# A change to a kernel

A Trainium2 kernel in raw Bass. Each change is traced through the code before it is run; then its result is given, and at the end why.

## The inputs

From the reference program:

~~~python
D_MODEL = 1024
BATCH = 1
SEQ = 512
DEPTH = 2
GRID_W = 64
CTX_LEN = 256
GROUP_W = D_MODEL // 4
D_MIX = 4 * GROUP_W
NA_HEADS = 4
NA_HD = GROUP_W // NA_HEADS
NA_KH = 8
NA_KW = 16
MLA_HEADS = 4
MLA_NOPE = 64
MLA_ROPE = 32
MLA_V = GROUP_W // MLA_HEADS
MLA_Q_RANK = 256
MLA_KV_RANK = 128
DIFF_HEADS = 4
DIFF_V = GROUP_W // DIFF_HEADS
DIFF_QK = DIFF_V // 2
SSD_D_INNER = GROUP_W
SSD_HD = 64
SSD_HEADS = SSD_D_INNER // SSD_HD
SSD_GROUPS = 2
SSD_STATE = 128
SSD_CONV = 5
SSD_CHUNK = 64
SSD_XBC = SSD_D_INNER + 2 * SSD_GROUPS * SSD_STATE
NA_IN = 3 * NA_HEADS * NA_HD
MLA_IN = MLA_Q_RANK + MLA_KV_RANK + MLA_ROPE
DIFF_IN = 2 * DIFF_HEADS * 2 * DIFF_QK + DIFF_HEADS * DIFF_V
SSD_IN = SSD_D_INNER + SSD_XBC + 2 * SSD_HEADS
N_IN = NA_IN + MLA_IN + DIFF_IN + SSD_IN
SPLIT_AT = [NA_IN, NA_IN + MLA_IN, NA_IN + MLA_IN + DIFF_IN]
ROPE_DIM = 32
ROPE_BASE = 10000.0
Q_BLOCK = 128
MOE_GROUPS = 4
MOE_EPG = 4
MOE_EXPERTS = MOE_GROUPS * MOE_EPG
MOE_TOP_K = 2
~~~

The reference program's inputs, by name, type and shape:

~~~text
x: float32 [1, 512, 1024]
c: float32 [1, 1024]
ctx: float32 [1, 256, 1024]
c_ctx: float32 [1024]
w_mod: float32 [2, 1024, 6144]
b_mod: float32 [2, 6144]
g_mix: float32 [2, 1024]
w_in: float32 [2, 1024, 2984]
w_out: float32 [2, 1024, 1024]
na_g_q: float32 [2, 64]
na_g_k: float32 [2, 64]
na_rel_bias: float32 [2, 4, 15, 31]
mla_g_qa: float32 [2, 256]
mla_w_qb: float32 [2, 256, 384]
mla_g_kva: float32 [2, 128]
mla_w_kvb: float32 [2, 128, 512]
mla_g_q: float32 [2, 96]
mla_g_k: float32 [2, 96]
diff_g_q: float32 [2, 32]
diff_g_k: float32 [2, 32]
diff_lambda: float32 [2, 4, 32]
diff_g_sub: float32 [2, 64]
ssd_conv_w: float32 [2, 5, 768]
ssd_conv_b: float32 [2, 768]
ssd_dt_bias: float32 [2, 2, 4]
ssd_a_log: float32 [2, 2, 4]
ssd_d: float32 [2, 2, 4]
ssd_g_norm: float32 [2, 256]
g_ffn: float32 [2, 1024]
moe_w_group: float32 [2, 1024, 4]
moe_b_group: float32 [2, 4]
moe_w_expert: float32 [2, 1024, 16]
moe_b_expert: float32 [2, 16]
moe_w_gate: float32 [2, 16, 1024, 512]
moe_w_up: float32 [2, 16, 1024, 512]
moe_w_down: float32 [2, 16, 512, 1024]
~~~

## The kernel

This version passes the check below. Parts that the changes do not touch are left out, as marked.

~~~python
from contextlib import ExitStack
import math
import numpy as np
import concourse.bass as bass
from concourse import mybir
ALU = mybir.AluOpType
ACT = mybir.ActivationFunctionType
AX = mybir.AxisListType
F32 = mybir.dt.float32
I32 = mybir.dt.int32
P = 128
D = 1024
DC = D // P
LAYERS = 2
CTX = 256
SEQ = 512
N = CTX + SEQ
# ... lines 18 to 26 left out
DQK = 32
# ... lines 28 to 39 left out
EXP, EPG, GROUPS, FF = 16, 4, 4, 512
FC = FF // P
# ... lines 42 to 48 left out
NBMAX = 36
# ... lines 50 to 60 left out
SUB = 32
# ... lines 62 to 76 left out
A_B = 0
# ... lines 78 to 84 left out
A_F = A_E + E_W
F_XB, F_KM, F_KN = 0, 3072, 6144
ARENA = A_F + 9216
M_X = 0
M_GU = [A_B + DC * N, A_B + DC * N + 2 * DC * FF, A_F - 1048]
M_D = [M_GU[1] + 2 * DC * FF, M_GU[1] + 2 * DC * FF + FC * D]
# ... lines 91 to 118 left out
    for L in range(LAYERS):
# ... lines 120 to 134 left out
def bc(ap, *free):
    return bass.AP(ap.tensor, ap.offset, [list(ap.ap[0])] + [list(x) for x in free])
# ... lines 137 to 143 left out
def build(nc, io, out):
    st = ExitStack()
    with st:
        sems = {}
        def S(name):
            if name not in sems:
                sems[name] = st.enter_context(nc.semaphore(name))
            return sems[name]
# ... lines 152 to 170 left out
        slots = sb("slots", NBMAX, I32)
        slot1 = sb("slot1", 1, I32)
        tail_n = sb("tail_n", LAYERS, I32)
        PS = st.enter_context(nc.psum_tensor("ps", [P, 8, 512], F32))
        dram = {}
        for nm, shape, dt in (("f_rows", (N + 1, D), F32),
                              ("y_rows", (NBMAX * P, D), F32), ("v_rows", (SEQ, GW), F32)):
            dram[nm] = nc.dram_tensor(nm, shape, dt).ap()
        hT = hT_[:, :].rearrange("p (c n) -> p c n", c=DC)
        def ar(off, n):
            return X[:, off:off + n]
# ... lines 182 to 285 left out
        for L in range(LAYERS):
# ... lines 287 to 299 left out
        def slots_before(L, par):
            last = max(n for u, n in O_SLOT.items() if u < U0[L] + len(UN[L]))
            return (last + 2 - par) // 2
# ... lines 303 to 334 left out
        def od_evacs(L, par):
            last = max(s for u, s in O_SLOT.items() if u < U0[L] + len(UN[L]) and ALLU[u][0] == "dif")
            return (last + 2 - par) // 2
# ... lines 338 to 350 left out
        KTN = [[sum(1 for kind, _ in KT[L] if kind < q) for q in range(5)] for L in range(LAYERS)]
# ... lines 352 to 355 left out
        def kt_evs(L, kind, par):
            return (KT0[L] + KTN[L][kind] + 1 - par) // 2
# ... lines 358 to 361 left out
        for L in range(LAYERS):
# ... lines 363 to 365 left out
        for L, dd, t in SU:
            YU.append(YU[-1] + (1 if t in out_tiles(L) else 0))
        ITEMS = [rank_items(L)[0] for L in range(LAYERS)]
        NI = [len(it) for it in ITEMS]
        I0 = [0, NI[0]]
        SUBS = [[(k, q) for k, it in enumerate(ITEMS[L]) for q in range(it[2])] for L in range(LAYERS)]
        NS = [len(x) for x in SUBS]
        G0 = [0, NS[0]]
        def subs_through(L, r):
# ... lines 375 to 389 stand in the diff
            return k + 1 if q == max(n - 2, 0) and k + 1 < NI[L] else None
# ... lines 391 to 408 left out
        def ncol(L, kind, n=P):
# ... lines 410 to 418 left out
        wo_at = [A_E + c * D for c in range(3)] + [A_E + 4096 + c * D for c in range(3)] + [A_D, A_D + D]
# ... lines 420 to 437 left out
        ftok = ar(A_F, 2 * D).rearrange("p (b n) -> p b n", b=2)
        wr = ar(A_F + 2 * D + N, DC * 32).rearrange("p (k n) -> p k n", k=DC)
        RT = A_F + 4 * D
# ... lines 441 to 445 left out
        lgT = ar(A_F + 2 * D, N)
        oh_row = ar(A_F + 6 * D, TOPK * NT * P).rearrange("p (k t n) -> p k t n", k=TOPK, t=NT)
        oh_blk = ar(A_F + 6 * D + TOPK * NT * P, TOPK * NT * NBMAX).rearrange("p (k t n) -> p k t n", k=TOPK, t=NT)
# ... lines 449 to 451 left out
        def xg(par):
            return ar(M_X + par * D, D)
        def xT(par):
            return ar(M_X + 2 * D + par * D, D)
        def silu_g(g):
            return ar(M_X + 4 * D + (g % 2) * P, P)
        def hid_g(g):
            return ar(M_X + 4 * D + 2 * P + (g % 2) * P, P)
        def hidT_g(g):
            return ar(M_X + 4 * D + 4 * P + (g % 2) * P, P)
# ... lines 462 to 477 stand in the diff
            return ar(M_GU[0] + (2 * (i % 4) + k) * D, D)
        def sq_tile(i):
            return ar(M_GU[1] + (i % 2) * D, D).rearrange("p (c n) -> p c n", c=DC)
# ... lines 481 to 483 left out
        restok = ar(A_F, 4 * D).rearrange("p (b n) -> p b n", b=4)
        gate_sub = ar(M_X + 4 * D + 14 * P, 2 * P)
        gate_row = rows[:, 0:D]
        def y_pair(i, k):
            return ar(M_GU[1] + (2 * i + k) * D, D)
        def win_loads(L, j):
            n = [sum(1 if CH[q][0] == "x" else len(CH[q][3]) for q in range(top) if q % 2 == j % 2) for top in (NCH, j + 1)]
            return 16 * (n[0] * L + n[1])
        def win_done(L, j):
            if CH[j][0] == "x":
                return S("xp_ps"), XM * L + CH[j][1] + CH[j][2]
            return S("pj_ps"), PJ0[L] + sum(1 for q, _ in JOBS[L] if q <= j)
        def tail_range(eng, L):
            eng.wait_ge(S("blk_ready"), 2 * L + 2)
            n = [eng.value_load(tail_n[0:1, l2:l2 + 1], min_val=1, max_val=1 + N_OVER) for l2 in range(L + 1)]
# ... lines 499 to 503 left out
        def _(sp):
            sp.dma_start(K[:, :], io["consts"]).then_inc(S("tables_in"), 16)
            sp.dma_start(cols[:, :], io["cols"]).then_inc(S("tables_in"), 16)
            for t in range(NT):
                src = io["ctx"][0, t * P:(t + 1) * P, :] if t < CT else io["x"][0, (t - CT) * P:(t - CT + 1) * P, :]
                sp.dma_start(ar(A_B + t * D, D), src).then_inc(S(f"x_in{t // 2}"), 16)
# ... lines 510 to 539 left out
            for L in range(LAYERS):
                if L:
                    sp.wait_ge(S("gu_ps"), subs_through(0, EXP - 3))
                    for i in range(MOD_LATE, MOD_LATE + 2):
                        mod_load(i)
                    sp.wait_ge(S("gu_ps"), G0[1])
                    for i in range(MOD_LATE + 2, MOD_LATE + 4):
                        mod_load(i)
                    sp.wait_ge(S("dn_ps"), G0[1])
# ... lines 549 to 556 left out
                for j in range(2, NCH):
# ... lines 558 to 563 left out
                    if j == 5:
# ... lines 565 to 567 left out
                        sp.dma_start(dram["v_rows"].rearrange("(t p) d -> p t d", p=P), p[:, CT:, PNV:PNV + GW]).then_inc(S("vn_out"), 16)
                    if j == 6:
                        sp.wait_ge(S("vn_out"), 16 * (L + 1))
                        for t in range(CT, NT):
                            vr = dram["v_rows"]
                            src = bass.AP(vr.tensor, vr.offset + 16 * (t - CT) * GW, [[GW, 16], [GRID * GW, 8], [1, GW]])
# ... lines 574 to 577 left out
                if L == 0:
                    sp.wait_ge(S("zeros"), 1)
                    for par in range(2):
                        half = NBMAX // 2 * P
                        sp.dma_start(dram["y_rows"][par * half:(par + 1) * half, :]
                                     .rearrange("(p r) (a b) -> p (r a) b", p=P, b=128),
                                     bc(zt[:, :], (0, half // P * 8), (1, 128))).then_inc(S(f"y_out{par}"), 16)
                    sp.dma_start(dram["f_rows"][N:N + 1, :].rearrange("p (a b) -> p a b", b=128), bc(zt[0:1, :], (0, 8), (1, 128))).then_inc(S("f_zero"), 16)
                sp.wait_ge(S("var_f"), L + 1)
                wov = io["w_out"][L].rearrange("(k p) n -> p k n", p=P)
                for c0, c1 in ((0, 3), (3, 6), (6, 8)):
                    sp.dma_start(ar(wo_at[c0], (c1 - c0) * D).rearrange("p (k n) -> p k n", k=c1 - c0), wov[:, c0:c1, :]
# ... lines 590 to 600 left out
                wgv = io["moe_w_gu"][L].rearrange("e (k p) n -> e p k n", p=P)
                wdv = io["moe_w_down"][L].rearrange("e (k p) n -> e p k n", p=P)
                def expert_at(pos):
                    if pos < FIXED:
# ... lines 605 to 620 stand in the diff
                if L == 0:
                    sp.wait_ge(S("wmod_used"), 4 * (MOD_ROUTE - 1))
# ... lines 623 to 627 left out
                load_down(0)
                if L == 0:
                    load_down(1)
                    sp.wait_ge(S("wmod_used"), 4 * MOD_LATE)
                load_gate_up(1)
                if L:
                    load_down(1)
                sp.wait_ge(S("blk_ready"), 2 * L + 1)
                sp.wait_ge(S("wtok_ready"), L + 1)
# ... lines 637 to 654 stand in the diff
            for q in range(2):
                sp.wait_ge(S(f"f_out{q}"), 16 * (NT // 2 + NT - CT))
        @block.tensor
        def _(pe):
            pe.wait_ge(S("tables_in"), 32)
            for t in range(NT):
# ... lines 661 to 664 left out
                for c in range(DC):
                    last = pe.transpose(PS[:, 2 * (t % 2) + c // 4, (c % 4) * P:(c % 4 + 1) * P],
                                        ar(A_B + t * D + c * P, P), ident)
# ... lines 668 to 797 left out
            def attention(L):
                n, u0 = len(UN[L]), U0[L]
                for par in range(2):
                    pe.wait_ge(S(f"kt_ev{par}"), kt_evs(L, 2, par))
                def operands(u, k):
# ... lines 803 to 807 left out
                    lo = DQK * (2 * (h % 2) + k)
# ... lines 809 to 883 left out
                for i in range(n + 3):
                    u = u0 + i
                    nf = len(fills(u - 2)) if 0 <= i - 2 < n else 0
                    if long_unit(L, i):
# ... lines 888 to 890 left out
                        if i == 1:
                            for n_ in range(KTN[L][3], KTN[L][4]):
                                key_transposes(L, n_)
                            for par in range(2):
                                pe.wait_ge(S(f"kt_ev{par}"), kt_evs(L, 4, par))
# ... lines 896 to 966 left out
            def out_proj(L):
                for par in range(2):
                    pe.wait_ge(S(f"at_ev{par}"), slots_before(L, par))
                    pe.wait_ge(S(f"fin_ev{par}"), (FIN0[L] + len(FIN[L])) // 2)
# ... lines 971 to 1057 left out
                pe.matmul(PS[:, 5, NT * EXP:(NT + 1) * EXP], ones, r_pre[:, T, :], start=True, stop=True).then_inc(S("rank_ps"), 1)
            def experts(L):
# ... lines 1060 to 1074 stand in the diff
                    k, sub = SUBS[L][g]
                    r, part, _ = it[k]
                    if sub == 0:
# ... lines 1078 to 1092 stand in the diff
                def h_transpose(g):
                    pe.wait_ge(S("h_done"), g0 + g + 1)
                    if g >= 2:
                        pe.wait_ge(S("hT_ev"), g0 + g - 1)
                    pe.transpose(PS[:, 4 + 3 * (g % 2), 0:P], hid_g(g), ident).then_inc(S("ht_ps"), 1)
# ... lines 1098 to 1135 stand in the diff
                    for c in range(DC):
                        last = pe.transpose(PS[:, c // 4, (c % 4) * P:(c % 4 + 1) * P], xg(par)[:, c * P:(c + 1) * P], ident)
# ... lines 1138 to 1140 left out
                    pe.wait_ge(S("t_gu"), 16 * o + 16)
                    for bk, w in ((2, wg), (3, wu)):
                        for c in range(DC):
                            last = pe.matmul(PS[:, bk, :], xT(par)[:, c * P:(c + 1) * P], w[:, c, :], start=(c == 0),
# ... lines 1145 to 1147 left out
                    for c in range(FC):
                        last = pe.transpose(PS[:, 4, c * P:(c + 1) * P], t_hid[:, c * P:(c + 1) * P], ident)
# ... lines 1150 to 1156 stand in the diff
                                             wd[:, c, half * 512:(half + 1) * 512], start=(c == 0), stop=(c == FC - 1))
# ... lines 1158 to 1163 stand in the diff
                    if i > MOD_LATE:
                        mod_columns(i - 1)
# ... lines 1166 to 1193 left out
            for L in range(LAYERS):
# ... lines 1195 to 1205 left out
                route_and_rows(L)
                experts(L)
                if L == 0:
                    combine()
            for i, t in enumerate(out_tiles(1)):
                for c in range(DC):
                    last = pe.transpose(PS[:, 2 * i + c // 4, (c % 4) * P:(c % 4 + 1) * P], hT[:, c, t * P:(t + 1) * P], ident)
                last.then_inc(S("tok_ps"), 1)
        @block.scalar
        def _(act):
# ... lines 1216 to 1220 left out
            act.sem_inc(S("t_y"), 1)
            def tokens_in():
                for t in range(NT):
                    act.wait_ge(S(f"x_in{t // 2}"), 32)
                    act.activation(ar(A_RAW, D), ar(A_B + t * D, D), ACT.Square, accum_out=ss[:, t:t + 1]).then_inc(S("sq_x"), 1)
                    act.wait_ge(S("tok_ps"), t + 1)
                    act.activation(hT[:, 0:4, t * P:(t + 1) * P], PS[:, 2 * (t % 2), :].rearrange("p (c n) -> p c n", c=4),
                                   ACT.Copy).then_inc(S("tok_a"), 1)
# ... lines 1229 to 1287 left out
            def in_proj(L):
                act.wait_ge(S("pads_ready"), L + 1)
                for m in range(XM + 1):
                    if m < XM:
# ... lines 1292 to 1295 left out
                        act.activation(raw[:, m % 2, 2:2 + CTX], PS[:, b0, 0:CTX], ACT.Copy)
                        act.activation(raw[:, m % 2, 6 + CTX:6 + 512], PS[:, b0, CTX:512], ACT.Copy)
# ... lines 1298 to 1302 left out
                for k, (j, t) in enumerate(JOBS[L]):
# ... lines 1304 to 1310 left out
                    act.activation(dst, PS[:, 4 + k % 2, 0:w], ACT.Silu if late_z else ACT.Copy).then_inc(S("pj_ev"), 1)
# ... lines 1312 to 1315 left out
                    if XB_AT <= k < XB_AT + 2:
                        for t2 in range(3 * (k - XB_AT), 3 * (k - XB_AT) + 3):
                            act.wait_ge(S("xb_ps"), NT * L + t2 + 1)
                            act.activation(xB[:, t2, :], PS[:, 6 + t2 % 2, :], ACT.Copy).then_inc(S("xb_ev"), 1)
# ... lines 1320 to 1345 left out
            def latent_evac(L, o):
                t, part = o // 3, o % 3
                act.wait_ge(S("lat_ps"), MOPS * L + o + 1)
                if part == 0:
                    act.activation(cT(t), PS[:, 7, 0:384].rearrange("p (c n) -> p c n", c=3), ACT.Copy).then_inc(S("lat_ev"), 1)
                elif part == 1:
                    act.activation(p[:, t, PMQ:PMQ + 384], PS[:, 7, 0:384], ACT.Copy).then_inc(S("lat_ev"), 1)
# ... lines 1353 to 1412 left out
            def attention(L):
# ... lines 1414 to 1426 left out
                def fill_evac(u, q):
# ... lines 1428 to 1433 left out
                    ins = act.activation(dst, src.rearrange("p (c n) -> p c n", c=dst.shape[1]), ACT.Copy)
                    if not shared(u, q):
                        ins.then_inc(S(f"at_ev{s % 2}"), 1)
                def output(u):
# ... lines 1438 to 1442 left out
                    for dst, src, r in out_parts(u, o):
                        ins = act.activation(dst, src, ACT.Copy) if r is None else act.activation(dst, src, ACT.Copy, scale=r)
                    ins.then_inc(S(f"at_ev{s % 2}"), 1)
                for i in range(n + 3):
# ... lines 1447 to 1472 left out
                    if i == FIN_AT[L]:
                        for par in range(2):
                            act.wait_ge(S(f"at_ev{par}"), od_evacs(L, par))
# ... lines 1476 to 1480 left out
                for f in range(0, len(FIN[L]), 2):
                    act.wait_ge(S("fin_ps"), FIN0[L] + f + 1)
                    act.activation(fin_dst(L, f), PS[:, f, :].rearrange("p (t c n) -> p t c n", t=2, c=2), ACT.Copy
                                   ).then_inc(S("fin_ev0"), 1)
            def rows_and_route(L):
                n = OTN[L]
                for i in range(n):
# ... lines 1488 to 1490 left out
                    act.activation(ftok[:, i % 2, :], PS[:, 2 * (i % 2):2 * (i % 2) + 2, :].rearrange("p b n -> p (b n)"),
                                   ACT.Copy).then_inc(S("ftok_a"), 1)
                    act.wait_ge(S("ftok_a"), OT0[L] + i + 1)
                    t = out_tiles(L)[i]
                    act.dma_start(dram["f_rows"][t * P:(t + 1) * P, :], ftok[:, i % 2, :]).then_inc(S(f"f_out{i % 2}"), 16)
                if L == LAYERS - 1:
                    act.wait_ge(S("ftok_ps"), OT0[L] + OTN[L] + 1)
                    act.activation(gate_row, PS[:, 0:2, :].rearrange("p b n -> p (b n)"), ACT.Copy)
                    act.activation(gate_sub, PS[:, 2, 0:2 * P], ACT.Copy).then_inc(S("gates_ready"), 1)
# ... lines 1500 to 1502 left out
            def experts(L):
                g0, it = G0[L], ITEMS[L]
# ... lines 1505 to 1511 stand in the diff
                    if g >= 2:
                        act.wait_ge(S("h_done"), g0 + g - 1)
                    act.activation(silu_g(g), PS[:, 2 + g % 2, 0:P], ACT.Silu).then_inc(S("silu_done"), 1)
                def y_store(g):
                    k, sub = SUBS[L][g]
# ... lines 1517 to 1543 stand in the diff
                    act.activation(xT(par)[:, 0:512], PS[:, 0, :], ACT.Copy).then_inc(S("t_act"), 1)
                    act.wait_ge(S("t_pe"), 6 * o + (2 * L + 4))
# ... lines 1546 to 1552 stand in the diff
                    act.wait_ge(S("t_act"), 3 * o + 3)
# ... lines 1554 to 1560 stand in the diff
                    cond_silu(0)
                    tokens_in()
# ... lines 1563 to 1573 left out
        def _(dve):
# ... lines 1575 to 1603 left out
            def token_norm():
                s6 = ss[:, 0:NT]
                dve.wait_ge(S("sq_x"), NT)
                dve.tensor_scalar(s6, s6, 1.0 / D, EPS, mul, ALU.add).then_inc(S("var_done"), 1)
# ... lines 1608 to 1956 left out
            def out_proj(L):
# ... lines 1958 to 1967 left out
                def variance(q):
                    a, b = OUT_SEGS[L][q]
                    dve.wait_ge(S("sq_used"), sq_base(L, 1) + DC * (q + 1))
                    dve.tensor_scalar(rs[:, a:b], PS[:, 6 + q, 0:b - a], 1.0 / D, EPS, mul, ALU.add).then_inc(S("var_done"), 1)
# ... lines 1972 to 2002 left out
            def route(L):
# ... lines 2004 to 2083 left out
                link(dve.tensor_scalar(base2, base2, float(P), float(P * (NI[L] + 1) - 1), mul, ALU.add))
# ... lines 2085 to 2113 left out
                dve.tensor_scalar(slots[:, :], PS[:, 6, 0:NBMAX], float(N), None, ALU.add).then_inc(S("slots_ready"), 1)
# ... lines 2115 to 2121 left out
            def experts(L):
                g0, it = G0[L], ITEMS[L]
# ... lines 2124 to 2130 stand in the diff
                    dve.tensor_tensor(hid_g(g), PS[:, 2 + g % 2, P:2 * P], silu_g(g), mul).then_inc(S("h_done"), 1)
                def h_evac(g):
                    dve.wait_ge(S("ht_ps"), g0 + g + 1)
                    if g >= 2:
                        dve.wait_ge(S("dn_ps"), g0 + g - 1)
                    dve.tensor_copy(hidT_g(g), PS[:, 4 + 3 * (g % 2), 0:P]).then_inc(S("hT_ev"), 1)
                def y_gated(g):
# ... lines 2138 to 2145 stand in the diff
                else:
                    for i in range(MOD_ROUTE, MOD_LATE):
# ... lines 2148 to 2150 left out
                    for n0, n in ((0, DC), (DC, TOPK * NT - DC)):
                        v = w_diag(n0 // NT, n0 % NT)
# ... lines 2153 to 2173 stand in the diff
                    dve.tensor_copy(xT(par)[:, 512:], PS[:, 1, :]).then_inc(S("t_dve"), 1)
                    dve.wait_ge(S("t_act"), 3 * o + 2)
                    dve.wait_ge(S("t_pe"), 6 * o + (2 * L + 5))
# ... lines 2177 to 2183 stand in the diff
                        dve.tensor_copy(ysb(par)[:, 512:], PS[:, 6, :]).then_inc(S("t_dve"), 1)
                    else:
                        dve.wait_ge(S("t_pe"), 6 * o + (2 * L + 7))
# ... lines 2187 to 2192 stand in the diff
                    if i > MOD_LATE:
                        mod_sum(i - 1)
# ... lines 2195 to 2199 left out
                for i in range(NT + 1):
# ... lines 2201 to 2208 left out
                    if i:
# ... lines 2210 to 2212 left out
                        dve.tensor_scalar(r, PS[:, 1 + 2 * (t % 2), (t // 2) * P:(t // 2 + 1) * P], 1.0 / D, EPS, mul, ALU.add
# ... lines 2214 to 2241 left out
        def _(pool):
            pool.memset(zt[:, :], 0.0).then_inc(S("zeros"), 1)
            for L in range(LAYERS):
# ... lines 2245 to 2254 left out
                pool.tensor_tensor(yd4, yd4, bc(f3[:, :, 0:4], (5, NT - t0), (1, 4), (0, HD)), ALU.mult).then_inc(S("mix_done"), 1)
                pool.wait_ge(S("slots_ready"), L + 1)
# ... lines 2257 to 2270 stand in the diff
                    pool.wait_ge(S("t_pe"), 6 * o + (2 * L + 1))
                    pool.tensor_copy(slot1[:, 0:1], slots[:, bass.ds(i + NI[L], 1)]).then_inc(S("t_slot"), 1)
# ... lines 2273 to 2282 stand in the diff
                        pool.wait_ge(S("comb_ps"), i - 3)
                    for k in range(TOPK):
                        pool.indirect_dma_start(
                            out=y_pair(i, k) if L else r12(i, k), out_offset=None, in_=dram["y_rows"],
                            in_offset=bass.IndirectOffsetOnAxis(ap=dest[:, k * NT + t:k * NT + t + 1], axis=0)
# ... lines 2288 to 2290 left out
def kernel(**inputs):
# ... lines 2292 to 2301 left out
    data["moe_w_gu"] = _np.concatenate([_np.asarray(inputs["moe_w_gate"]), _np.asarray(inputs["moe_w_up"])], axis=-1)
# ... lines 2303 to 2305 left out
    data["rows"] = _np.concatenate([_np.asarray(inputs[nm]).reshape(LAYERS, -1) for nm, _ in ROWS], axis=1)
    bm = _np.asarray(inputs["b_mod"]).reshape(LAYERS, 48, P).transpose(2, 0, 1).reshape(P, -1)
    gs = _np.stack([_np.asarray(inputs[nm]).reshape(LAYERS, DC, P) for nm in ("g_mix", "g_ffn")], axis=1)
    cv = _np.concatenate([_np.asarray(inputs["ssd_conv_w"]), _np.asarray(inputs["ssd_conv_b"])[:, None, :]], axis=1)
# ... lines 2310 to 2316 left out
    data["cols"] = _np.ascontiguousarray(_np.concatenate([bm, gs.transpose(3, 0, 1, 2).reshape(P, -1), cv, cs, gn.reshape(P, -1)], axis=1))
    for name, a in data.items():
        arrays[f"in_{name}"] = a
        io[name] = nc.dram_tensor(f"in_{name}", a.shape, _mybir.dt.from_np(a.dtype), kind="ExternalInput").ap()
    out = nc.dram_tensor("out", (1, SEQ, D), F32, kind="ExternalOutput").ap()
# ... lines 2322 to 2324 left out
~~~

## The check

Each version is built for the chip and then run in the instruction-level simulator with its race detector on. The run must end, and the outputs must be finite and agree with the reference within bounds. A version can fail by a data race, a semaphore race, a deadlock, NaN or inf, wrong values, a read of memory that it has not written, or a refusal by the build. The simulator fills memory that was never written with NaN and refuses most reads of bytes that still belong to an earlier tile.

## Change 1, to the kernel above

~~~diff
--- before.py
+++ after.py
@@ -375,15 +375,23 @@
             return G0[L] + sum(1 for k, _ in SUBS[L] if ITEMS[L][k][0] <= r)
         def first_sub(L, k):
             return SUBS[L].index((k, 0))
+        TAIL_E, TAIL_I = [EXP - 1, 12], [NI[0], 12]
+        def ring_e(L, pos):
+            return pos + 1 if pos >= TAIL_E[L] else pos
+        def ring_i(L, k):
+            return k + 1 if k >= TAIL_I[L] else k
+        def item_par(L, k):
+            return ring_i(L, k) % 2
         def parity_items(L, k):
-            return (NI[0] + 1 - k % 2) // 2 * L + k // 2
-        def stores(L, k):
-            return 4 * sum(1 for l2, j in [(l2, j) for l2 in range(L + 1) for j in range(NI[l2])]
-                           if j % 2 == k % 2 and (l2 < L or j < k))
-        def gu_loads(L, pos):
-            return 5 * L + pos // 3 + 1
-        def wd_loads(L, pos):
-            return (8 - pos % 2) * L + pos // 2 + 1
+            return sum(1 for l2 in range(L + 1) for j in range(NI[l2]) if item_par(l2, j) == item_par(L, k) and (l2 < L or j < k))
+        def stores(L, par, k):
+            return 4 * sum(1 for l2 in range(L + 1) for j in range(NI[l2]) if item_par(l2, j) == par and (l2 < L or j < k))
+        def slot_loads(n, L, pos):
+            return sum(1 for l2 in range(L + 1) for j in range(EXP - 1)
+                       if ring_e(l2, j) % n == ring_e(L, pos) % n and (l2 < L or j <= pos))
+        def slot_before(n, L, pos):
+            r = ring_e(L, pos) - n
+            return None if r == TAIL_E[L] else r - 1 if r > TAIL_E[L] else r
         def next_item(L, g):
             k, q = SUBS[L][g]
             n = ITEMS[L][k][2]
@@ -462,16 +470,16 @@
         t_hid, t_hidT = ar(M_X + 4 * D + 6 * P, FF), ar(M_X + 4 * D + 6 * P + FF, FF)
         def ysb(par):
             return ar(M_Y + par * D, D)
-        def gu_w(pos):
-            return ar(M_GU[pos % 3], 2 * DC * FF).rearrange("p (k n) -> p k n", k=DC)
-        def gate_w(pos):
-            return gu_w(pos)[:, :, 0:FF]
-        def up_w(pos):
-            return gu_w(pos)[:, :, FF:2 * FF]
-        def down_w(pos):
-            return ar(M_D[pos % 2], FC * D).rearrange("p (k n) -> p k n", k=FC)
-        def gate_up_cols(pos, c, q):
-            return bc(ar(M_GU[pos % 3] + 2 * c * FF + q * P, 1), (FF, 2), (1, P))
+        def gu_w(r):
+            return ar(M_GU[r % 3], 2 * DC * FF).rearrange("p (k n) -> p k n", k=DC)
+        def gate_w(r):
+            return gu_w(r)[:, :, 0:FF]
+        def up_w(r):
+            return gu_w(r)[:, :, FF:2 * FF]
+        def down_w(r):
+            return ar(M_D[r % 2], FC * D).rearrange("p (k n) -> p k n", k=FC)
+        def gate_up_cols(r, c, q):
+            return bc(ar(M_GU[r % 3] + 2 * c * FF + q * P, 1), (FF, 2), (1, P))
         def y_item(k):
             return dram["y_rows"][k * P:(k + 1) * P, :]
         def r12(i, k):
@@ -605,16 +613,24 @@
                         return ORDER[pos]
                     return sp.value_load(blk_e[0:1, pos - FIXED:pos - FIXED + 1], min_val=0, max_val=EXP - 1)
                 def load_gate_up(pos):
-                    e = expert_at(pos)
+                    e, r = expert_at(pos), ring_e(L, pos)
                     if pos >= 3:
-                        sp.wait_ge(S("gu_ps"), subs_through(L, pos - 3))
-                    sp.dma_start(gu_w(pos), wgv[bass.ds(e, 1)].rearrange("e p k n -> p (e k) n")).then_inc(S(f"gu_in{pos % 3}"), 16)
+                        q = slot_before(3, L, pos)
+                        if q is None:
+                            sp.wait_ge(S("xt_ps"), I0[L] + TAIL_I[L] + 1)
+                        else:
+                            sp.wait_ge(S("gu_ps"), subs_through(L, q))
+                    sp.dma_start(gu_w(r), wgv[bass.ds(e, 1)].rearrange("e p k n -> p (e k) n")).then_inc(S(f"gu_in{r % 3}"), 16)
                 def load_down(pos):
-                    e = expert_at(pos)
+                    e, r = expert_at(pos), ring_e(L, pos)
                     if pos >= 2:
-                        sp.wait_ge(S("dn_ps"), subs_through(L, pos - 2))
-                    sp.dma_start(down_w(pos), wdv[bass.ds(e, 1)].rearrange("e p k n -> p (e k) n")
-                                 ).then_inc(S(f"wd_in{pos % 2}"), 16)
+                        q = slot_before(2, L, pos)
+                        if q is None:
+                            sp.wait_ge(S("xt_ps"), I0[L] + TAIL_I[L] + 1)
+                        else:
+                            sp.wait_ge(S("dn_ps"), subs_through(L, q))
+                    sp.dma_start(down_w(r), wdv[bass.ds(e, 1)].rearrange("e p k n -> p (e k) n")
+                                 ).then_inc(S(f"wd_in{r % 2}"), 16)
                 if L == 0:
                     sp.wait_ge(S("wmod_used"), 4 * (MOD_ROUTE - 2))
                 load_gate_up(0)
@@ -637,18 +653,21 @@
                 for q in range(2):
                     sp.wait_ge(S(f"f_out{q}"), 16 * (NT // 2 * L + OTN[L] // 2))
                 load_gate_up(2)
-                for pos in range(3, EXP - 1):
+                for pos in range(3, TAIL_E[L]):
                     load_gate_up(pos)
                     load_down(pos - 1)
-                load_down(EXP - 2)
+                load_down(TAIL_E[L] - 1)
                 lo, n_tail = tail_range(sp, L)
                 with sp.Fori(0, n_tail) as i:
                     o = i + lo
                     e = sp.value_load(blk_e[0:1, bass.ds(i + (RANKED - 1), 1)], min_val=0, max_val=EXP - 1)
                     sp.wait_ge(S("t_pe"), 6 * o + (2 * L + 1))
-                    sp.dma_start(gu_w(EXP - 1), wgv[bass.ds(e, 1)].rearrange("e p k n -> p (e k) n")).then_inc(S("t_gu"), 16)
+                    sp.dma_start(gu_w(TAIL_E[L]), wgv[bass.ds(e, 1)].rearrange("e p k n -> p (e k) n")).then_inc(S("t_gu"), 16)
                     sp.wait_ge(S("t_pe"), 6 * o + (2 * L + 2))
-                    sp.dma_start(down_w(EXP - 1), wdv[bass.ds(e, 1)].rearrange("e p k n -> p (e k) n")).then_inc(S("t_wd"), 16)
+                    sp.dma_start(down_w(TAIL_E[L]), wdv[bass.ds(e, 1)].rearrange("e p k n -> p (e k) n")).then_inc(S("t_wd"), 16)
+                for pos in range(TAIL_E[L], EXP - 1):
+                    load_gate_up(pos)
+                    load_down(pos)
             for i in range(NT - CT):
                 sp.wait_ge(S("tok_d"), NT + i + 1)
                 sp.dma_start(out[0, i * P:(i + 1) * P, :], restok[:, i, :]).then_inc(S(f"f_out{i % 2}"), 16)
@@ -1060,15 +1079,16 @@
                 g0, it = G0[L], ITEMS[L]
                 if L == LAYERS - 1:
                     pe.wait_ge(S("gates_ready"), 1)
-                gu_free, wd_free = [subs_through(L, EXP - 4)], subs_through(L, EXP - 3)
+                gu_free, wd_free = [subs_through(L, TAIL_E[L] - 3)], subs_through(L, TAIL_E[L] - 2)
+                gt = first_sub(L, TAIL_I[L]) if TAIL_I[L] < NI[L] else NS[L]
                 def x_transposes(k):
                     n = SUB * it[k][2]
-                    pe.wait_ge(S(f"xg_in{k % 2}"), 16 * (parity_items(L, k) + 1))
+                    pe.wait_ge(S(f"xg_in{item_par(L, k)}"), 16 * (parity_items(L, k) + 1))
                     if I0[L] + k > 0:
                         pe.wait_ge(S("xT_a"), I0[L] + k)
                         pe.wait_ge(S("xT_d"), I0[L] + k)
                     for c in range(DC):
-                        last = pe.transpose(PS[:, c // 4, (c % 4) * P:(c % 4) * P + n], xg(k % 2)[0:n, c * P:(c + 1) * P],
+                        last = pe.transpose(PS[:, c // 4, (c % 4) * P:(c % 4) * P + n], xg(item_par(L, k))[0:n, c * P:(c + 1) * P],
                                             ident[0:n, 0:n])
                     last.then_inc(S("xt_ps"), 1)
                 def gate_up(g):
@@ -1078,15 +1098,15 @@
                         pe.wait_ge(S("xT_a"), I0[L] + k + 1)
                         pe.wait_ge(S("xT_d"), I0[L] + k + 1)
                         if part == 0:
-                            pe.wait_ge(S(f"gu_in{r % 3}"), 16 * gu_loads(L, r))
+                            pe.wait_ge(S(f"gu_in{ring_e(L, r) % 3}"), 16 * slot_loads(3, L, r))
                     if g >= 2:
                         pe.wait_ge(S("h_done"), g0 + g - 1)
                     free = g0 + g in gu_free or g0 + g - 2 == wd_free
                     for c in range(DC):
                         for q in range(4):
                             a = c * P + sub * SUB
-                            last = pe.matmul(PS[32 * q:32 * q + 32, 2 + g % 2, 0:2 * P], xT(k % 2)[:, a:a + SUB],
-                                             gate_up_cols(r, c, q), start=(c == 0), stop=(c == DC - 1))
+                            last = pe.matmul(PS[32 * q:32 * q + 32, 2 + g % 2, 0:2 * P], xT(item_par(L, k))[:, a:a + SUB],
+                                             gate_up_cols(ring_e(L, r), c, q), start=(c == 0), stop=(c == DC - 1))
                             if free and c == 0 and q == 0:
                                 last.then_inc(S("t_pe"), 1)
                     last.then_inc(S("gu_ps"), 1)
@@ -1098,38 +1118,43 @@
                 def down(g):
                     k, sub = SUBS[L][g]
                     r, part, _ = it[k]
-                    wd = down_w(r)
+                    wd = down_w(ring_e(L, r))
                     pe.wait_ge(S("hT_ev"), g0 + g + 1)
                     if sub == 0 and part == 0:
-                        pe.wait_ge(S(f"wd_in{r % 2}"), 16 * wd_loads(L, r))
+                        pe.wait_ge(S(f"wd_in{ring_e(L, r) % 2}"), 16 * slot_loads(2, L, r))
                     if g >= 2:
                         pe.wait_ge(S("y_a"), g0 + g - 1)
                     for c in range(FC):
                         for q in range(4):
                             last = pe.matmul(PS[32 * q:32 * q + 32, 5 + g % 2, 0:2 * P], hidT_g(g)[:, c * SUB:(c + 1) * SUB],
                                              wd[:, c, q * 2 * P:(q + 1) * 2 * P], start=(c == 0), stop=(c == FC - 1))
-                            if g == NS[L] - 2 and g0 + g == wd_free and c == 0 and q == 0:
+                            if g == gt - 2 and g0 + g == wd_free and c == 0 and q == 0:
                                 last.then_inc(S("t_pe"), 1)
                     last.then_inc(S("dn_ps"), 1)
-                x_transposes(0)
+                def run(a, ga, gb):
+                    x_transposes(a)
+                    for g in range(ga, gb):
+                        gate_up(g)
+                        k = next_item(L, g)
+                        if k is not None and k != TAIL_I[L]:
+                            x_transposes(k)
+                        if g > ga:
+                            h_transpose(g - 1)
+                        if g > ga + 1:
+                            down(g - 2)
+                def last_ones(gb):
+                    h_transpose(gb - 1)
+                    down(gb - 2)
+                    down(gb - 1)
                 if L == 0:
                     pe.wait_ge(S("acol_ready"), 3)
-                for g in range(NS[L]):
-                    gate_up(g)
-                    if next_item(L, g) is not None:
-                        x_transposes(next_item(L, g))
-                    if g >= 1:
-                        h_transpose(g - 1)
-                    if g >= 2:
-                        down(g - 2)
+                run(0, 0, gt)
                 lo, n_tail = tail_range(pe, L)
-                h_transpose(NS[L] - 1)
-                down(NS[L] - 2)
-                down(NS[L] - 1)
-                pe.wait_ge(S("xT_a"), I0[L] + NI[L])
-                pe.wait_ge(S("xT_d"), I0[L] + NI[L])
-                par = NI[L] % 2
-                wg, wu, wd = gate_w(EXP - 1), up_w(EXP - 1), down_w(EXP - 1)
+                last_ones(gt)
+                pe.wait_ge(S("xT_a"), I0[L] + TAIL_I[L])
+                pe.wait_ge(S("xT_d"), I0[L] + TAIL_I[L])
+                par = TAIL_I[L] % 2
+                wg, wu, wd = gate_w(TAIL_E[L]), up_w(TAIL_E[L]), down_w(TAIL_E[L])
                 with pe.Fori(0, n_tail) as i:
                     o = i + lo
                     pe.wait_ge(S("t_xg"), 16 * o + 16)
@@ -1150,7 +1175,7 @@
                     last.then_inc(S("t_pe"), 1)
                     pe.wait_ge(S("t_dve"), 4 * o + 3)
                     pe.wait_ge(S("t_wd"), 16 * o + 16)
-                    pe.wait_ge(S("y_a"), g0 + NS[L])
+                    pe.wait_ge(S("y_a"), g0 + gt)
                     for half in range(2):
                         for c in range(FC):
                             last = pe.matmul(PS[:, 5 + half, :], t_hidT[:, c * P:(c + 1) * P],
@@ -1158,6 +1183,9 @@
                         last.then_inc(S("t_pe"), 1)
                     pe.wait_ge(S("t_dve"), 4 * o + 4)
                     pe.wait_ge(S("t_act"), 3 * o + 3)
+                if gt < NS[L]:
+                    run(TAIL_I[L], gt, NS[L])
+                    last_ones(NS[L])
             def combine():
                 for i in range(MOD_LATE, 2 * MODN):
                     mod_job(i)
@@ -1505,7 +1533,7 @@
                 def x_evac(k):
                     n = SUB * it[k][2]
                     act.wait_ge(S("xt_ps"), I0[L] + k + 1)
-                    act.activation(xT(k % 2)[:, 0:512].rearrange("p (c n) -> p c n", c=4)[:, :, 0:n],
+                    act.activation(xT(item_par(L, k))[:, 0:512].rearrange("p (c n) -> p c n", c=4)[:, :, 0:n],
                                    PS[:, 0, :].rearrange("p (c n) -> p c n", c=4)[:, :, 0:n], ACT.Copy).then_inc(S("xT_a"), 1)
                 def gate(g):
                     act.wait_ge(S("gu_ps"), g0 + g + 1)
@@ -1517,27 +1545,31 @@
                     if L == 0:
                         act.wait_ge(S("dn_ps"), g0 + g + 1)
                         if sub == 0:
-                            act.wait_ge(S(f"y_out{k % 2}"), 16 + 16 * stores(L, k))
-                        act.activation(ysb(k % 2)[:, sub * 256:(sub + 1) * 256], PS[:, 5 + g % 2, 0:256], ACT.Copy
+                            act.wait_ge(S(f"y_out{item_par(L, k)}"), 16 + 16 * stores(L, item_par(L, k), k))
+                        act.activation(ysb(item_par(L, k))[:, sub * 256:(sub + 1) * 256], PS[:, 5 + g % 2, 0:256], ACT.Copy
                                        ).then_inc(S("y_a"), 1)
                     n = it[k][2]
                     if sub == n - 1:
                         act.wait_ge(S("y_a"), g0 + g + 1)
                         for q in range(4):
                             act.dma_start(y_item(k)[0:SUB * n, q * 256:(q + 1) * 256].rearrange("(b s) c -> s b c", s=SUB),
-                                          ysb(k % 2)[32 * q:32 * q + 32, 0:n * 256].rearrange("s (b c) -> s b c", c=256)
-                                          ).then_inc(S(f"y_out{k % 2}"), 16)
-                x_evac(0)
-                for g in range(NS[L]):
-                    gate(g)
-                    if next_item(L, g) is not None:
-                        x_evac(next_item(L, g))
-                    if g >= 2:
-                        y_store(g - 2)
+                                          ysb(item_par(L, k))[32 * q:32 * q + 32, 0:n * 256].rearrange("s (b c) -> s b c", c=256)
+                                          ).then_inc(S(f"y_out{item_par(L, k)}"), 16)
+                gt = first_sub(L, TAIL_I[L]) if TAIL_I[L] < NI[L] else NS[L]
+                def run(a, ga, gb):
+                    x_evac(a)
+                    for g in range(ga, gb):
+                        gate(g)
+                        k = next_item(L, g)
+                        if k is not None and k != TAIL_I[L]:
+                            x_evac(k)
+                        if g > ga + 1:
+                            y_store(g - 2)
+                run(0, 0, gt)
                 lo, n_tail = tail_range(act, L)
-                y_store(NS[L] - 2)
-                y_store(NS[L] - 1)
-                par = NI[L] % 2
+                y_store(gt - 2)
+                y_store(gt - 1)
+                par = TAIL_I[L] % 2
                 with act.Fori(0, n_tail) as i:
                     o = i + lo
                     act.wait_ge(S("t_pe"), 6 * o + (2 * L + 3))
@@ -1546,7 +1578,8 @@
                     act.activation(t_hid, PS[:, 2, :], ACT.Silu).then_inc(S("t_act"), 1)
                     act.wait_ge(S("t_pe"), 6 * o + (2 * L + 7))
                     if L == 0:
-                        act.wait_ge(S(f"y_out{par}"), 16 + 16 * stores(L, NI[L]))
+                        act.wait_ge(S(f"y_out{par}"), 16 + 16 * stores(L, par, TAIL_I[L]))
+                        act.wait_ge(S("t_y"), 16 * o + 1)
                         act.activation(ysb(par)[:, 0:512], PS[:, 5, :], ACT.Copy).then_inc(S("t_act"), 1)
                     else:
                         act.sem_inc(S("t_act"), 1)
@@ -1554,7 +1587,11 @@
                     act.wait_ge(S("t_dve"), 4 * o + 4)
                     act.dma_start(dram["y_rows"].rearrange("(b p) n -> b p n", p=P)[bass.ds(i + NI[L], 1)]
                                   .rearrange("b p n -> p (b n)"), ysb(par)).then_inc(S("t_y"), 16)
-                    act.wait_ge(S("t_y"), 16 * o + 17)
+                if gt < NS[L]:
+                    run(TAIL_I[L], gt, NS[L])
+                    y_store(NS[L] - 2)
+                    y_store(NS[L] - 1)
+                act.wait_ge(S("t_y"), 16 * (n_tail + lo) + 1)
                 act.sem_inc(S("y_all"), 1)
             for L in range(LAYERS):
                 if L == 0:
@@ -2124,7 +2161,7 @@
                 def x_evac(k):
                     n = SUB * it[k][2]
                     dve.wait_ge(S("xt_ps"), I0[L] + k + 1)
-                    dve.tensor_copy(xT(k % 2)[:, 512:].rearrange("p (c n) -> p c n", c=4)[:, :, 0:n],
+                    dve.tensor_copy(xT(item_par(L, k))[:, 512:].rearrange("p (c n) -> p c n", c=4)[:, :, 0:n],
                                     PS[:, 1, :].rearrange("p (c n) -> p c n", c=4)[:, :, 0:n]).then_inc(S("xT_d"), 1)
                 def up(g):
                     dve.wait_ge(S("silu_done"), g0 + g + 1)
@@ -2138,8 +2175,10 @@
                     k, sub = SUBS[L][g]
                     dve.wait_ge(S("dn_ps"), g0 + g + 1)
                     if sub == 0:
-                        dve.wait_ge(S(f"y_out{k % 2}"), 16 + 16 * stores(L, k))
-                    dve.tensor_tensor(ysb(k % 2)[:, sub * 256:(sub + 1) * 256], PS[:, 5 + g % 2, 0:256], gate_sub, mul
+                        dve.wait_ge(S(f"y_out{item_par(L, k)}"), 16 + 16 * stores(L, item_par(L, k), k))
+                        if k == TAIL_I[L] + 1:
+                            dve.wait_ge(S("t_y"), 16 * (n_tail + lo) + 1)
+                    dve.tensor_tensor(ysb(item_par(L, k))[:, sub * 256:(sub + 1) * 256], PS[:, 5 + g % 2, 0:256], gate_sub, mul
                                       ).then_inc(S("y_a"), 1)
                 if L == LAYERS - 1:
                     dve.wait_ge(S("gates_ready"), 1)
@@ -2153,21 +2192,27 @@
                         last = dve.tensor_tensor(bc(v, (P, n), (1, P)), bc(ident, (0, n), (1, P)), bc(wtok[:, n0:n0 + 1], (1, n), (0, P)), mul)
                     last.then_inc(S("diag_ready"), 1)
                     mod_scale(1, 0, 4 * MOD_NORM, [0])
-                x_evac(0)
-                for g in range(NS[L]):
-                    up(g)
-                    if next_item(L, g) is not None:
-                        x_evac(next_item(L, g))
-                    if g >= 1:
-                        h_evac(g - 1)
-                    if L == LAYERS - 1 and g >= 2:
-                        y_gated(g - 2)
+                gt = first_sub(L, TAIL_I[L]) if TAIL_I[L] < NI[L] else NS[L]
+                def run(a, ga, gb):
+                    x_evac(a)
+                    for g in range(ga, gb):
+                        up(g)
+                        k = next_item(L, g)
+                        if k is not None and k != TAIL_I[L]:
+                            x_evac(k)
+                        if g > ga:
+                            h_evac(g - 1)
+                        if L == LAYERS - 1 and g > ga + 1:
+                            y_gated(g - 2)
+                def last_ones(gb):
+                    h_evac(gb - 1)
+                    if L == LAYERS - 1:
+                        y_gated(gb - 2)
+                        y_gated(gb - 1)
+                run(0, 0, gt)
                 lo, n_tail = tail_range(dve, L)
-                h_evac(NS[L] - 1)
-                if L == LAYERS - 1:
-                    y_gated(NS[L] - 2)
-                    y_gated(NS[L] - 1)
-                par = NI[L] % 2
+                last_ones(gt)
+                par = TAIL_I[L] % 2
                 with dve.Fori(0, n_tail) as i:
                     o = i + lo
                     dve.wait_ge(S("t_pe"), 6 * o + (2 * L + 3))
@@ -2177,7 +2222,7 @@
                     dve.tensor_tensor(t_hid, PS[:, 3, :], t_hid, mul).then_inc(S("t_dve"), 1)
                     dve.wait_ge(S("t_pe"), 6 * o + (2 * L + 6))
                     dve.tensor_copy(t_hidT, PS[:, 4, :]).then_inc(S("t_dve"), 1)
-                    dve.wait_ge(S(f"y_out{par}"), 16 + 16 * stores(L, NI[L]))
+                    dve.wait_ge(S(f"y_out{par}"), 16 + 16 * stores(L, par, TAIL_I[L]))
                     dve.wait_ge(S("t_y"), 16 * o + 1)
                     if L == 0:
                         dve.wait_ge(S("t_pe"), 6 * o + (2 * L + 8))
@@ -2187,6 +2232,9 @@
                         dve.tensor_tensor(ysb(par)[:, 0:512], PS[:, 5, :], gate_row[:, 0:512], mul)
                         dve.wait_ge(S("t_pe"), 6 * o + (2 * L + 8))
                         dve.tensor_tensor(ysb(par)[:, 512:], PS[:, 6, :], gate_row[:, 512:], mul).then_inc(S("t_dve"), 1)
+                if gt < NS[L]:
+                    run(TAIL_I[L], gt, NS[L])
+                    last_ones(NS[L])
             def combine():
                 for i in range(MOD_LATE, 2 * MODN):
                     mod_evac(i)
@@ -2257,14 +2305,16 @@
                 for q in range(2):
                     pool.wait_ge(S(f"f_out{q}"), 16 * (NT // 2 * L + OTN[L] // 2))
                 pool.wait_ge(S("f_zero"), 16)
-                for k in range(NI[L]):
+                def token_rows(k):
                     n = SUB * ITEMS[L][k][2]
                     if k >= 2:
-                        pool.wait_ge(S("xt_ps"), I0[L] + k - 1)
+                        pool.wait_ge(S("xt_ps"), I0[L] + (k if TAIL_I[L] <= k <= TAIL_I[L] + 1 else k - 1))
                     pool.indirect_dma_start(
-                        out=xg(k % 2)[0:n], out_offset=None, in_=dram["f_rows"],
-                        in_offset=bass.IndirectOffsetOnAxis(ap=slots[0:n, k:k + 1], axis=0)).then_inc(S(f"xg_in{k % 2}"), 16)
-                pool.wait_ge(S("xt_ps"), I0[L] + NI[L] - 1)
+                        out=xg(item_par(L, k))[0:n], out_offset=None, in_=dram["f_rows"],
+                        in_offset=bass.IndirectOffsetOnAxis(ap=slots[0:n, k:k + 1], axis=0)).then_inc(S(f"xg_in{item_par(L, k)}"), 16)
+                for k in range(TAIL_I[L]):
+                    token_rows(k)
+                pool.wait_ge(S("xt_ps"), I0[L] + TAIL_I[L] - 1)
                 lo, n_tail = tail_range(pool, L)
                 with pool.Fori(0, n_tail) as i:
                     o = i + lo
@@ -2273,10 +2323,12 @@
                     pool.wait_ge(S("t_slot"), o + 1)
                     pool.nop(nofuse=True)
                     pool.indirect_dma_start(
-                        out=xg(NI[L] % 2), out_offset=None, in_=dram["f_rows"],
+                        out=xg(TAIL_I[L] % 2), out_offset=None, in_=dram["f_rows"],
                         in_offset=bass.IndirectOffsetOnAxis(ap=slot1[:, 0:1], axis=0)).then_inc(S("t_xg"), 16)
+                for k in range(TAIL_I[L], NI[L]):
+                    token_rows(k)
                 for k in range(2):
-                    pool.wait_ge(S(f"y_out{k}"), 16 + 16 * stores(L, NI[L] + (NI[L] + k) % 2))
+                    pool.wait_ge(S(f"y_out{k}"), 16 + 16 * stores(L, k, NI[L]))
                 pool.wait_ge(S("y_all"), L + 1)
                 for i, t in enumerate(out_tiles(L)):
                     if L == 0 and i >= 4:
~~~

### Trace

1. The hunks in order:
 - Helpers: `TAIL_E = [15, 12]`, `TAIL_I = [NI[0], 12]`, ring indices, item parity, and recounted `stores`, `slot_loads`, `slot_before`.
 - Weight views indexed by ring number r: `M_GU[r % 3]`, `M_D[r % 2]`.
 - SP: load waits and `gu_in`/`wd_in` names; the tail loop moves before positions 12..14 in layer 1.
 - PE: `gu_free`, `wd_free`, `gt`, operands by `item_par`, `run`/`last_ones` around the tail; the `acol_ready` wait precedes `x_transposes(0)`.
 - ACT: the same split; the `t_y` wait leaves the loop end, and layer 0 gains one before `ysb`.
 - DVE: the same split; an added `t_y` wait at item `TAIL_I+1`.
 - Pool: `token_rows` split around the tail; new `xt_ps` thresholds; recounted final waits.

2. Layer 0. Positions 0..14 keep `ring_e = pos`, and items keep `k % 2`. `slot_loads(3,0,pos)` gives `pos//3+1`. With `gt = NS[0]` the second run is skipped. `wd_free = subs_through(0,13)` and `gu_free = subs_through(0,12)` are the old values. The final waits count each parity as before.

3. Does the earlier `pe.wait_ge(S("acol_ready"), 3)` close a cycle? The old code waited there before `gate_up(0)`. ACT and DVE go from `x_evac(0)` straight to `gate(0)`/`up(0)`, so a third increment behind `x_evac(0)` on either would have had to follow `gate_up(0)` and would have hung the old version too. DVE's mod work stands before `x_evac(0)` in both versions. Pool's `token_rows(2)`, which needs `xt_ps`, shows no such increment. No cycle is shown.

4. Weight slots, layer 1. Rings are 0..11, tail 12, then 13, 14, 15. Gate/up slots: the tail takes slot 0 (after position 9), position 12 slot 1 (after 10), 13 slot 2 (after 11), 14 slot 0 (after the tail). `slot_before(3)` gives 10, 11, None. Down slots: tail 0 (after 10), position 12 slot 1 (after 11), 13 slot 0 (after the tail), 14 slot 1 (after 12). `slot_before(2)` gives 11, None, 12. All agree.

5. Does None really mean that the tail is over? It waits `xt_ps >= I0+13`, thus `x_transposes(12)`. That call is skipped in the first run by `k != TAIL_I[L]` and opens `run(TAIL_I[L], gt, NS[L])` after PE's loop. The Trainium skill's TensorE page states that MATMULs start and complete in program order, so the tail's weight reads have ended.

6. Load counts. Layer 0 gives 5 loads per gate/up slot and 8/7 per down slot. In layer 1, position 12 is load 5+5 on `gu_in1`; `slot_loads(3,1,12)` counts positions 1, 4, 7, 10, 12, which is five. For down, position 12 counts 1, 3, 5, 7, 9, 11, 12 on `wd_in1`: seven, plus layer 0's seven. Tail loads use `t_gu` and `t_wd` and are not counted. Each reload waits for PE to have consumed the previous load on its semaphore, so two loads do not mix.

7. Tail release on `t_pe`. Layer 1 needs +1 for position 9's gate/up and +2 for position 10's down. The first comes in the first sub of position 10. The second comes in `gate_up(f+2)`, f being the first sub of position 11, or in `down(gt-2)` when f = gt-2. If position 11 had one sub, or item 12 began a position before 12, the increment would fall after the tail and hang. `rank_items` is left out, so this is unsettled. The old code needed two or more subs at position 14 in the same way, and position 11 stands earlier in the ranking. Layer 1 averages 64 rows per expert (1024/16), within one 128-row item, which fits item 12 beginning position 12.

8. With exactly two subs, f = gt-2, and `gate_up(gt)` satisfies `g0 + g - 2 == wd_free` again, giving an extra `t_pe`. Can it meet a tail wait wrongly? PE reaches it only after `t_dve >= 4*o+4` and `t_act >= 3*o+3` of the last trip, and after `t_xg`, `t_gu` and `t_wd`. Every engine's `t_pe` wait is then behind it, and layer 1 is the last user. The surplus is harmless.

9. `xg`/`xT`. Items 10, 11, tail, 12, 13, 14 use parity 0, 1, 0, 1, 0, 1. Pool waits `xt_ps` I0+11 before the tail (item 10 read), I0+12 for item 12 (item 11 read), I0+13 for item 13 (tail read, since item 12 follows it on PE), and I0+13 for item 14 (item 12 read). `parity_items` gives 6 earlier odd items for k=12, 6 even for k=13 and 7 odd for k=14, plus layer 0's count; the `xg_in` thresholds match. `xT(1)` is rewritten for item 12 after `xt_ps` 13, behind item 11's matmuls.

10. PSUM around the tail. Entering: banks 0/1 wait `xT_a`/`xT_d` I0+12; banks 2/3 were read before `h_done`, which `h_transpose(gt-1)` awaited; banks 4/7 were released by `hT_ev`; banks 5/6 wait `y_a` g0+gt. Leaving: `t_act` 3 and `t_dve` 4 cover silu, hid, hidT and both ysb reads, so no reader remains when item 12 starts.

11. Drain and refill. First run: downs through gt-3, then `h_transpose(gt-1)`, `down(gt-2)`, `down(gt-1)`. DVE mirrors this with `h_evac(gt-1)` and `y_gated(gt-2)`, `y_gated(gt-1)`; ACT stores the same two. Second run: `gate_up(gt)`, `gate_up(gt+1)` with `h_transpose(gt)`, then `down(gt)` at gt+2. Each sub is processed once. `down(gt)` waits `y_a` g0+gt-1, already met.

12. `ysb`. The tail uses `ysb(0)`, after item 10's stores (`stores(1,0,12)` counts layer 1's six even items plus layer 0's) and `t_y` 16*o+1. Removing ACT's loop-end wait: in layer 0 ACT waits `t_y` before writing its half and DVE before its own; in layer 1 only DVE writes, and ACT's store follows `t_dve`. So two `t_y` stores never overlap. Item 12 uses `ysb(1)` after item 11's stores; item 13 uses `ysb(0)` and waits `t_y >= 16*(n_tail+lo)+1`; item 14 waits item 12's stores. `n_tail` is assigned before `y_gated` first takes that branch, which only the second run does.

13. Deadlock in the second run: SP finishes the tail loop and loads 12 (gate/up 10 and down 11 done), then down 13 and gate/up 14 on `xt_ps`, which Pool's item 12 rows supply; down 14 needs down of 12, whose weights are loaded. No cycle.

14. Layer end. Pool waits both `y_out` totals and `y_all`, which ACT raises after all tail stores. `y_pair` then covers slot 1 (8 × 1024 floats), whose last reader, position 12, has finished.

15. Ranking: no fault follows from the printed lines. The residual risk is the item/rank alignment and sub count in the hidden `rank_items` (step 7). The riskiest new access is item 13's write of `ysb(0)`, closed by DVE's `t_y` wait. The forecast is a pass.

Verdict before the run: it passes the check (chance of passing: 79 in 100).

### Result

The version failed with a data race.

~~~text
PsumBankConflict: PSUM bank conflict (core 0): PE WRITE(ps) and the earlier DVE READ(ps) both use PSUM bank 5, partitions 0-31, and nothing orders them: the earlier instruction is DVE instruction #1701 and engine PE is only synchronized with DVE instructions through #1700.
Prior Instruction I-17843 : DVE TensorTensor wait:S[y_out1]>=1040 out=[dt.float32@arena_set+31744:[[43032, 128], [1, 256]]] in=[dt.float32@ps_set+2560:[[4096, 128], [1, 256]], dt.float32@arena_set+5888:[[43032, 128], [1, 256]]] op=AluOpType.mult  update:S[y_a]++1
Current Instruction I-11862 :  PE Matmult out=[dt.float32@ps_set+2560:[[4096, 128], [1, 128]]] in=[dt.float32@consts_set:[[1188, 128], [1, 128]], dt.float32@hT_set+3584:[[6144, 128], [1, 128]]] start_tensor_calc=True stop_tensor_calc=True is_transpose=True tile_size=(128, 128) tile_position=(0, 0) 
~~~

## Trying a fix

The message sets PE's closing transpose of `hT` (offset 3584 is c = 4, t = 4, so i = 2 and bank 2*2+1 = 5) against DVE's `y_gated` read `PS[:, 5 + g % 2, 0:256]`. In layer 1's second run `down(NS[L] - 1)` waits for `hT_ev` of `h_evac(NS[L] - 1)` but for `y_a` only up to g0+NS[L]-2. DVE's `last_ones` gives `y_gated(NS[L] - 2)` right after that `h_evac`: likely #1701 after #1700. Formerly the tail loop came last, and its `y_a` and `t_dve` waits covered these reads. Moving it ahead of the added `last_ones(NS[L])` left both final reads, banks 5 and 6, uncovered. PE needs `y_a` at g0+NS[L] before leaving `experts(1)`; one wait there covers both banks and leaves the pipelined downs alone. Banks 0 to 4 and 7 are already released by `xT_a`, `xT_d`, `h_done` and `hT_ev`.

~~~diff
--- before.py
+++ after.py
@@ -1187,4 +1187,5 @@
                     run(TAIL_I[L], gt, NS[L])
                     last_ones(NS[L])
+                    pe.wait_ge(S("y_a"), g0 + NS[L])
             def combine():
                 for i in range(MOD_LATE, 2 * MODN):
~~~

Each layer 1 sub raises `y_a` once, on DVE, so g0+NS[L] is exactly the total and is reached after the last `y_gated`. Those reads need only PE's finished downs and stores already under way, so the wait closes no cycle. Both banks 5 and 6 are then free for the closing transposes. The remaining risk is a second fault in the final gathers or the output, which this conflict could have hidden; their printed ordering through `y_all` looks complete. Chance of passing: 88 in 100.

The patched version passed the check.

The run confirms that PE's missing `y_a` wait was the fault; the patched version was not run on a chip. The patch cures it and keeps the moved tail. Standing before the output loop, the wait also holds i = 0 and i = 1, whose banks 0 to 3 are not those of `y_gated`. A place just before i = 2 would have been enough. The numbering of DVE's instructions remains a likely reading.

## Why change 1 failed

The rule is on the Trainium skill's PSUM page: two engines must not be in one PSUM bank and quadrant unordered. Before the change every trip of the tail, the last work of the layer, held `pe.wait_ge(S("y_a"), g0 + NS[L])` and ended on the `t_dve` and `t_act` waits.

A chip is exposed to harm: the PSUM page gives `PSUM_COLLISION` and wrong reads, and an early transpose would replace the expert output before it is read (not run).

The trace in hindsight. What step 10 says under "Leaving" is true, but it stops short: it asked only whether readers remained when item 12 starts, and never repeated the question where the second run ends. Step 14, "Layer end", followed Pool and `y_pair` alone. No step visited the printed loop `for i, t in enumerate(out_tiles(1))`, so PE's next use of banks 5 and 6 was assumed safe.

Step 11 had the needed threshold nearby, the `y_a` wait of `down(g)`, but did not apply it to the last two subs. Step 15 is the false step: its claim that no fault follows from the printed lines was wrong, and so were its choice of item 13's write of `ysb(0)` as the riskiest access and its forecast of a pass.

The doubt in step 7 about item alignment was not the failure: layer 1 had already run past its tail when the conflict arose, and the patched version keeps that arrangement.

To carry over. When a loop that ended a phase is moved before other work, list the waits inside it that protected what follows the phase. For each PSUM bank the next code on that engine writes, find the wait that covers the last reads of the new final work.
